# A change to a kernel

A Trainium2 kernel in raw Bass. Each change is traced through the code before it is run; then its result is given, and at the end why.

## The inputs

From the reference program:

~~~python
D_MODEL = 1024
BATCH = 1
SEQ = 2048
DEPTH = 2
CHUNK = 64
N_META = 16
Q_BLOCK = 128
N_MIXERS = 2
MLA_HEADS = 16
QK_NOPE = 64
QK_ROPE = 32
V_HEAD = 64
Q_LORA = 384
KV_LORA = 256
MLA_WIDTH = MLA_HEADS * V_HEAD
MLA_IN = Q_LORA + KV_LORA + QK_ROPE + MLA_WIDTH
ROPE_BASE = 10000.0
CONV_WIDTH = D_MODEL
CONV_K = 3
CONV_IN = 4 * CONV_WIDTH
DN_ALPHA = (2 * DEPTH) ** 0.25
DN_BETA = (8 * DEPTH) ** -0.25
N_MLA_LAYERS = (DEPTH + 1) // 2
N_CONV_LAYERS = DEPTH // 2
LN_EPS = 1e-5
RMS_EPS = 1e-6
NEG_INF = -1e30
kernel_name = 'chunked_mla_shortconv_deepnorm_trunk'
_drawn_inputs = setup_inputs
def setup_inputs(seed: int = 0) -> dict:
    key = jax.random.key(seed)
    ks = jax.random.split(key, 20)
    f32 = jnp.float32
    nrm = lambda k, shape, s: jax.random.normal(k, shape, f32) * s
    x = nrm(ks[0], (BATCH, SEQ, D_MODEL), 1.0)
    offset = jax.random.randint(ks[1], (BATCH, 1), 0, 8, dtype=jnp.int32) * CHUNK
    positions = (offset + jnp.arange(SEQ, dtype=jnp.int32)[None, :]).astype(jnp.int32)
    meta_tokens = nrm(ks[2], (N_META, D_MODEL), 1.0)
    ln_g = 1.0 + nrm(ks[3], (DEPTH, D_MODEL), 0.02)
    ln_b = nrm(ks[4], (DEPTH, D_MODEL), 0.02)
    mla_w_in = nrm(ks[5], (N_MLA_LAYERS, D_MODEL, MLA_IN), D_MODEL ** -0.5)
    mla_q_norm_g = 1.0 + nrm(ks[6], (N_MLA_LAYERS, Q_LORA), 0.02)
    mla_w_uq = nrm(ks[7], (N_MLA_LAYERS, Q_LORA, MLA_HEADS * (QK_NOPE + QK_ROPE)), Q_LORA ** -0.5)
    mla_kv_norm_g = 1.0 + nrm(ks[8], (N_MLA_LAYERS, KV_LORA), 0.02)
    mla_w_uk = nrm(ks[9], (N_MLA_LAYERS, KV_LORA, MLA_HEADS * QK_NOPE), KV_LORA ** -0.5)
    mla_w_uv = nrm(ks[10], (N_MLA_LAYERS, KV_LORA, MLA_HEADS * V_HEAD), KV_LORA ** -0.5 * DN_BETA)
    mla_w_o = nrm(ks[11], (N_MLA_LAYERS, MLA_WIDTH, D_MODEL), MLA_WIDTH ** -0.5 * DN_BETA)
    conv_w_in = nrm(ks[12], (N_CONV_LAYERS, D_MODEL, CONV_IN), D_MODEL ** -0.5)
    conv_w = nrm(ks[13], (N_CONV_LAYERS, CONV_K, CONV_WIDTH), CONV_K ** -0.5)
    conv_w_out = nrm(ks[14], (N_CONV_LAYERS, CONV_WIDTH, D_MODEL), CONV_WIDTH ** -0.5 * DN_BETA)
    return {'x': x, 'positions': positions, 'meta_tokens': meta_tokens,
            'ln_g': ln_g, 'ln_b': ln_b,
            'mla_w_in': mla_w_in, 'mla_q_norm_g': mla_q_norm_g, 'mla_w_uq': mla_w_uq,
            'mla_kv_norm_g': mla_kv_norm_g, 'mla_w_uk': mla_w_uk, 'mla_w_uv': mla_w_uv,
            'mla_w_o': mla_w_o,
            'conv_w_in': conv_w_in, 'conv_w': conv_w, 'conv_w_out': conv_w_out}
def setup_inputs(seed=0):
    import zlib
    import numpy as np
    out = dict(_drawn_inputs(seed))
    spreads = {}
    factors = {'meta_tokens': 8.0,
     'mla_w_in': 5.577,
     'mla_q_norm_g': 8.0,
     'mla_w_uq': 6.371,
     'mla_kv_norm_g': 8.0,
     'mla_w_uk': 6.791,
     'mla_w_uv': 5.574,
     'mla_w_o': 5.581}
    for name, (base, spread) in spreads.items():
        noise = np.random.default_rng([zlib.crc32(name.encode()), seed]).standard_normal(out[name].shape)
        drawn = base * np.exp(spread * noise) if base else spread * noise
        out[name] = __import__('jax').numpy.asarray(drawn.astype(out[name].dtype))
    for name, factor in factors.items():
        out[name] = (out[name] * factor).astype(out[name].dtype)
    return out
~~~

## The kernel

This version passes the check below. Parts that the changes do not touch are left out, as marked.

~~~python
import concourse.bass as bass
import numpy as np
from concourse import mybir
from collections import namedtuple
from contextlib import ExitStack
F32 = mybir.dt.float32
F32R = mybir.dt.float32r
I32 = mybir.dt.int32
ALU = mybir.AluOpType
ACT = mybir.ActivationFunctionType
AX = mybir.AxisListType.X
P = 128
D = 1024
KD = D // P
SEQ, META = 2048, 16
T = SEQ + META
PAD = P - META
TP = T + PAD
HEADS, NOPE, ROPE, VH = 16, 64, 32, 64
PAIRS = HEADS // 2
QL, KVL = 384, 256
KQ, KKV = QL // P, KVL // P
# ... lines 23 to 27 left out
HALF = 512
NT = SEQ // P
TURN = float(2 * np.pi)
TURN1 = 6.28125
TURN2 = float(np.float32(np.floor((TURN - TURN1) * 2**22) / 2**22))
TURN3 = TURN - TURN1 - TURN2
ROUND = 12582912.0
PI_BELOW = 3.1415925
# ... lines 36 to 38 left out
    return nc.tensor.matmul(out, w_lo, x_hi, start=False, stop=stop)
def round_hi(nc, out, x, zero):
    shape = list(x.shape)
    none = zero[:, 0:1] if len(shape) == 2 else zero[:, 0:1].rearrange("p (a b) -> p a b", b=1)
    return nc.gpsimd.tensor_tensor(out, x, none.to_broadcast(shape), ALU.add)
CA = 258
# ... lines 45 to 51 stand in the diff
def value_tiles(c):
    tiles = [(0, META)] + [(META + P * b, P) for b in range(SEQ // P)]
    return [(t0, n) for t0, n in tiles if c * CA < t0 + n <= c * CA + CA]
def outputs_of(kind, g):
    if kind == "z":
        return [("z", m, None, "ACT") for m in range(KD)]
    if g >= NCA:
# ... lines 59 to 62 left out
OUTS_OF = {(kind, g): [r for r, o in enumerate(OUTS) if o[:2] == (kind, g)] for kind, g in STEPS_P if kind != "p"}
TAKER = [o[5] for o in OUTS]
TAKEN = [TAKER[:r + 1].count(TAKER[r]) for r in range(len(OUTS))]
STAGE = 8
def stage_slots():
    slot, stores, after, at = [], [0] * STAGE, [], 0
    last, queries_stored = [None] * STAGE, []
    for o in OUTS:
        n = 2 if o[2] in "vr" else 1
        at = (at + n - 1) // n * n % STAGE
        used = range(at, at + n)
        after.append(sorted({last[s] for s in used if last[s] is not None}))
        for s in used:
            of = s if o[2] == "r" else at
# ... lines 77 to 81 left out
        at = (at + n) % STAGE
    return slot, after, [16 * n for n in stores], queries_stored
SLOT, SLOT_AFTER, STORED, QUERIES_STORED = stage_slots()
# ... lines 85 to 92 left out
    last, loads, free, value = [-1] * 4, [0] * 4, [], []
# ... lines 94 to 100 left out
PIECES_AT = {("p", 0): [("uk", 0), ("uk", 1)], ("o", 0): [("uv", 0), ("uv", 1)],
# ... lines 102 to 111 left out
def load_queries(sp, raw, h, queries, semaphore, parts=range(3)):
    qn_d, qc_d, qs_d = queries
    at = 32 * (h % 4)
    of = qn_d[h // 2, 64 * (h % 2):64 * (h % 2) + 64, :], qc_d[h // 4, at:at + 32, :], qs_d[h // 4, at:at + 32, :]
    for n in parts:
        sp.dma_start(raw[(0, 64, 96)[n]:(64, 96, P)[n], :], of[n]).then_inc(semaphore, 16)
def load_values(sp, raw_v, h, v_d, semaphore, parts=range(3)):
    cols = slice(h * VH, h * VH + VH)
    blocks = raw_v.rearrange("p (b d) -> p b d", d=VH)
    for n in parts:
        if n == 0:
            sp.dma_start(blocks[0:META, 0, :], v_d[0:META, cols]).then_inc(semaphore, 16)
        else:
            b = (n - 1) * (NT // 2)
            sp.dma_start(blocks[:, 1 + b:1 + b + NT // 2, :], v_d[META + P * b:META + P * b + T // 2 // P * P, cols].rearrange("(b p) c -> p b c", p=P)).then_inc(semaphore, 16)
def stage_p(nc, own, dram):
    x_a, w_x, w_uk, w_uv, w_uq, pos, rope_c, gains, ident_d, k_d, kr_d, v_d, queries, z_d = dram
    wx_hi, wx_lo, region, rot, stage = own.big_hi, own.big_lo, own.region, own.rot, own.stage
    work, small, w_raw = own.work, own.small, own.w_raw
    stored = own.stored
    with ExitStack() as ctx:
        sb = lambda n, s, d=F32: ctx.enter_context(nc.sbuf_tensor(n, s, d))
        sem = lambda n: ctx.enter_context(nc.semaphore(n))
        x_raw = own.x_raw.rearrange("p (k t) -> p k t", t=CA)
        x_hi, x_lo = sb("p_x_hi", [P, 2, KD, CA], F32R), sb("p_x_lo", [P, 2, KD, CA], F32R)
        means, g_sb, rc = own.means, own.gains, own.rope
# ... lines 138 to 149 stand in the diff
        consts_set, angle, sined = sem("p_consts_set"), sem("p_angle"), sem("p_sined")
# ... lines 151 to 157 stand in the diff
        LAST_P = 2 * NCA - 1
        tiles_of = lambda g: KKV if g < NCA else KQ
        copied_before = lambda g: KKV * min(g, NCA) + KQ * max(g - NCA, 0)
        latent_hi = lambda g: (region[:, LATENT:LATENT + KKV * T].rearrange("p (k t) -> p k t", t=T)[:, :, chunk_cols(g)] if g < NCA else
                               region[:, LATENT + g % 2 * KQ * CA:][:, 0:KQ * CA].rearrange("p (k t) -> p k t", t=CA))
        latent_lo = lambda g: (region[:, LATENT + KKV * T:LATENT + 2 * KKV * T].rearrange("p (k t) -> p k t", t=T)[:, :, chunk_cols(g)] if g < NCA else
                               region[:, LATENT + KKV * T + g % 2 * KQ * CA:][:, 0:KQ * CA].rearrange("p (k t) -> p k t", t=CA))
# ... lines 165 to 173 left out
                return region[:, UQ_AT[n] + lo * KQ * P:][:, 0:KQ * P]
            return region[:, ((2 * (name == "uv") + lo) * KKV + n) * D:][:, 0:D]
        def stage_of(r, rows=P):
            return stage[0:rows, SLOT[r] * CA:SLOT[r] * CA + (HALF if OUTS[r][2] == "v" else CA)]
        def bank_of(r, rows=P):
# ... lines 179 to 184 stand in the diff
            if g >= 2 and g - 2 <= LAST_P:
                eng.wait_ge(proj, 3 * (g - 2) + 3)
            elif g >= 2:
                eng.wait_ge(made, OUTS_OF["z", g - 2][-1] + 1)
        @block.sync
        def _(sp):
# ... lines 191 to 196 left out
            def load_x(g):
                sp.wait_ge(x_split, x_split_count(g - 1))
                sp.dma_start(x_raw[:, :, :], x_a[g % NCA]).then_inc(x_in, 16)
            def load_half_x0(n):
                sp.dma_start(x_raw[:, 4 * n:4 * n + 4, :], x_a[0, :, 4 * n:4 * n + 4, :]).then_inc(x0_in[n], 16)
            def store(r):
                kind, g, what, m, half, _ = OUTS[r]
                sp.wait_ge(taken[TAKER[r]], TAKEN[r])
                if what == "v":
                    t0, rows = value_tiles(g)[m]
                    to = v_d[t0:t0 + rows, half * HALF:half * HALF + HALF]
                else:
                    to = {"k": k_d, "q": queries[0], "r": queries[1], "z": z_d}[what][m, :, chunk_cols(g)]
# ... lines 210 to 223 stand in the diff
            load_piece(4)
            load_x(2)
            load_piece(5)
            load_piece(6)
# ... lines 228 to 238 stand in the diff
                        load_piece(next_piece)
                        next_piece += 1
                    continue
                if kind == "o" and g < LAST_P:
                    load_x(g + 3)
# ... lines 244 to 250 stand in the diff
                    sp.wait_ge(c_split, LAST_P + 1)
                    sp.dma_start(rot[64:96, :], kr_d).then_inc(first_in, 16)
                    for half in range(2):
                        sp.dma_start(rot[96 + 16 * half:112 + 16 * half, :], kr_d[16 - 16 * half:32 - 16 * half, :]).then_inc(first_in, 16)
                    sp.dma_start(rot[0:64, :], k_d[0, 0:64, :]).then_inc(first_in, 16)
                    load_values(sp, own.raw_v, 0, v_d, first_in)
                    sp.dma_start(own.ident[:, :], ident_d).then_inc(first_in, 16)
                if kind == "z" and g == QUERIES_IN:
                    sp.wait_ge(first_split, 2)
# ... lines 260 to 265 stand in the diff
                if g == LAST_P:
                    load_piece(next_piece)
                    next_piece += 1
            assert next_piece == len(PIECES), next_piece
        @block.gpsimd
        def _(pool):
            nc.gpsimd.memset(means[:, 0, :], 1.0 / KVL).then_inc(consts_set, 1)
            nc.gpsimd.memset(means[:, 1, :], 1.0 / QL).then_inc(consts_set, 1)
            steps = [0]
            def then(ins):
# ... lines 276 to 285 stand in the diff
                act.wait_ge(x_in, 16 * g)
                x_free(act, g)
                nc.scalar.activation(x_hi[:, g % 2], x_raw[:, :, :], ACT.Copy).then_inc(xh_done, 1)
            def split_weights(pieces):
                for name, n in pieces:
                    i = PIECE[name, n]
                    act.wait_ge(w_in[PIECES[i][2]], PIECE_IN[i])
                    if name == "uq":
                        act.wait_ge(made, OUTS_OF["o", NCA - 1][-1] + 1)
                    elif name == "x" and 8 <= n < 11:
                        act.wait_ge(proj, 3 * NCA)
                    elif name == "x" and n >= 11:
                        act.wait_ge(proj, 3 * (LAST_P + 1))
                    nc.scalar.activation(piece_to(i, 0), piece_raw(i), ACT.Copy).then_inc(w_hi_done, 1)
            def copies(g):
                for j in range(tiles_of(g)):
                    act.wait_ge(proj, 3 * g + j + 1)
# ... lines 303 to 312 stand in the diff
            def latent(g):
                act.wait_ge(normed, g + 1)
                nc.scalar.activation(latent_hi(g), craw[:, 0:tiles_of(g), :], ACT.Copy).then_inc(c_hi_done, 1)
# ... lines 316 to 323 stand in the diff
                act.wait_ge(x0_in[n], 16)
                nc.scalar.activation(x_hi[:, 0, 4 * n:4 * n + 4], x_raw[:, 4 * n:4 * n + 4, :], ACT.Copy).then_inc(xh_done, 1)
            def first_keys():
                act.wait_ge(first_in, FIRST_KEYS)
                act.wait_ge(made, OUTS_OF["o", LAST_P][-1] + 1)
                nc.scalar.activation(k_hi[:, 0, :], rot[:, :], ACT.Copy).then_inc(first_hi, 1)
                nc.scalar.activation(k_hi[64:P, 1, :], rot[64:P, :], ACT.Copy).then_inc(first_hi, 1)
            def first_queries():
                act.wait_ge(first_in, FIRST_KEYS + 48)
                nc.scalar.activation(q_hi[:, 0, :], rot[:, :], ACT.Copy).then_inc(first_hi, 1)
# ... lines 334 to 340 left out
            for kind, g in STEPS_P:
                if kind == "p":
                    if g == 0:
                        continue
                    if g == 1:
                        root(0)
                        split_x(2)
# ... lines 348 to 370 stand in the diff
                        take(r)
                    if kind == "o" and g < LAST_P:
                        root(g + 1)
                    for r in mine[1 if keys else 2:3 if keys else 4]:
                        take(r)
# ... lines 376 to 390 left out
        def _(pe):
            def bank_free(g, j):
                if g == 0:
                    return
                if g <= NCA and j == KKV:
                    pe.wait_ge(k_turned, 1 if g == 1 else g + 1)
# ... lines 397 to 406 left out
            def project(g, tiles=range(3)):
                if g:
                    pe.wait_ge(x_split, x_split_count(g))
                for j in tiles:
                    if g in (0, NCA):
                        pe.wait_ge(w_split, PIECE["x", j + 3 * (g >= NCA)] + 1)
# ... lines 413 to 472 left out
        def _(dve):
            steps = [0]
            def then(ins):
                steps[0] += 1
                ins.then_inc(dve_step, 1)
                dve.wait_ge(dve_step, steps[0])
            def split_x(g):
                dve.wait_ge(xh_done, x_hi_count(g))
                nc.vector.tensor_tensor(x_lo[:, g % 2], x_raw[:, :, :], x_hi[:, g % 2].bitcast(F32), ALU.subtract).then_inc(x_split, 1)
            def split_weights(pieces):
                for name, n in pieces:
                    i = PIECE[name, n]
                    dve.wait_ge(w_hi_done, i + 1)
                    nc.vector.tensor_tensor(piece_to(i, 1), piece_raw(i), piece_to(i, 0).bitcast(F32), ALU.subtract).then_inc(w_split, 1)
            def squares(g):
# ... lines 488 to 491 left out
                nc.vector.tensor_tensor(sq[:, 0:n, :], craw[:, 0:n, :], craw[:, 0:n, :], ALU.mult).then_inc(squared, 1)
            def keep_key():
                dve.wait_ge(proj, 3)
                dve.wait_ge(angle_step, 1)
                nc.vector.tensor_copy(kt, banks[:, 2, 0:CA]).then_inc(k_turned, 1)
# ... lines 497 to 514 stand in the diff
            def inverse(g):
                dve.wait_ge(rooted, g + 1)
                then(nc.vector.reciprocal(rt, rt))
            def newton(g):
                then(nc.vector.tensor_tensor(tmp, rt, rt, ALU.mult))
                then(nc.vector.tensor_tensor(tmp, tmp, ms, ALU.mult))
                then(nc.vector.tensor_scalar(tmp, tmp, -0.5, 1.5, ALU.mult, ALU.add))
                then(nc.vector.tensor_tensor(rt, rt, tmp, ALU.mult))
            def normalise(g):
                n, first = tiles_of(g), 0 if g < NCA else KKV
                for j in range(n):
                    last = nc.vector.scalar_tensor_tensor(craw[:, j, :], craw[:, j, :], g_sb[:, first + j:first + j + 1], rt, ALU.mult, ALU.mult)
                last.then_inc(normed, 1)
            def latent(g):
                dve.wait_ge(c_hi_done, g + 1)
# ... lines 530 to 537 stand in the diff
                            last = nc.vector.tensor_tensor(to[part:part + 64], bank_of(r)[part:part + 64], rot[table:table + 64, chunk_cols(OUTS[r][1])], ALU.mult)
                    last.then_inc(taken["DVE"], 1)
                else:
                    nc.vector.tensor_copy(stage_of(r), bank_of(r)).then_inc(taken["DVE"], 1)
            def split_half_x0(n):
                dve.wait_ge(xh_done, n + 1)
                part = slice(4 * n, 4 * n + 4)
                ins = nc.vector.tensor_tensor(x_lo[:, 0, part], x_raw[:, part, :], x_hi[:, 0, part].bitcast(F32), ALU.subtract)
                ins.then_inc(x_split, 1)
            def first_keys():
                dve.wait_ge(first_hi, 2)
                nc.vector.tensor_tensor(k_lo[:, 0, :], rot[:, :], k_hi[:, 0, :].bitcast(F32), ALU.subtract).then_inc(first_split, 1)
                nc.vector.tensor_tensor(k_lo[64:P, 1, :], rot[64:P, :], k_hi[64:P, 1, :].bitcast(F32), ALU.subtract).then_inc(first_split, 1)
            def first_queries():
                dve.wait_ge(first_hi, 3)
                nc.vector.tensor_tensor(q_lo[:, 0, :], rot[:, :], q_hi[:, 0, :].bitcast(F32), ALU.subtract).then_inc(first_split, 1)
# ... lines 554 to 562 left out
            for kind, g in STEPS_P:
                if kind == "p":
                    if g == 0:
                        continue
                    if g == 1:
                        mean_taken(0)
                        inverse(0)
                        newton(0)
                        normalise(0)
# ... lines 572 to 592 stand in the diff
                        then(nc.vector.tensor_scalar(rot[:, :], rot[:, :], SCALE, None, ALU.mult))
                    continue
                if kind == "z":
                    if g + 1 < 3 * NCA:
                        split_x(g + 1)
                    if g == KEYS_SPLIT:
# ... lines 599 to 602 left out
                mine = [r for r in OUTS_OF[kind, g] if TAKER[r] == "DVE"]
                chain = g < LAST_P
                extra = list(PIECES_AT.get((kind, g), ()))
                if g >= NCA:
# ... lines 607 to 613 left out
                    take(mine[1])
                    if chain:
                        newton(g + 1)
                        normalise(g + 1)
                    take(mine[2])
                    if chain:
                        latent(g + 1)
# ... lines 621 to 626 stand in the diff
                    take(r)
                if chain:
                    mean_taken(g + 1)
                for r in mine[first:first + 1]:
                    take(r)
                if chain:
                    inverse(g + 1)
# ... lines 634 to 651 left out
GROUND_P = 2 * P + KKV + KQ + 3
def own_memory(nc, ctx, outer, ident, ground, big_hi, big_lo):
    sb = lambda n, s, d=F32: ctx.enter_context(nc.sbuf_tensor(n, s, d))
    sem = lambda n: outer.enter_context(nc.semaphore(n))
# ... lines 656 to 658 left out
    rot, work, small, w_raw, x_raw, stage = (arena[:, sum(sizes[:n]):sum(sizes[:n + 1])] for n in range(6))
# ... lines 660 to 662 left out
    means, g_sb, rc = (ground[:, sum(sizes) + at:sum(sizes) + to] for at, to in ((0, 2 * P), (2 * P, 2 * P + KKV + KQ), (2 * P + KKV + KQ, GROUND_P)))
    return Own(region, big_hi, big_lo, rot, work, small, w_raw, x_raw, stage, means.rearrange("p (a c) -> p a c", c=P), g_sb, rc, ground[:, sum(sizes):], raw_v, o_b, o_t, p, ident,
               [sem(f"stored{i}") for i in range(STAGE)],
# ... lines 666 to 719 left out
    last = [letter for letter, late in zip(order, lagging) if late]
# ... lines 721 to 732 left out
def stage_b(nc, own, dram):
    k_d, v_d, queries, z_d, w_o, o_d, r_d, g_d = dram
    ident, wo_hi, wo_lo, raw, raw_v, p, o_b, o_t = own.ident, own.big_hi, own.big_lo, own.rot, own.raw_v, own.p, own.o_b, own.o_t
    stored = own.stored
    k_hi, k_lo, q_hi, q_lo = first_parts(own)
    raw_w = own.work[:, 0:D]
    with ExitStack() as ctx:
        sb = lambda n, s, d=F32: ctx.enter_context(nc.sbuf_tensor(n, s, d))
        sem = lambda n: ctx.enter_context(nc.semaphore(n))
# ... lines 742 to 766 left out
        half = lambda n: slice(64 * (n % 2), 64 * (n % 2) + 64)
# ... lines 768 to 774 left out
        def _(sp):
# ... lines 776 to 803 left out
            def sums(h):
                sp.wait_ge(r_done, h + 1)
                sp.dma_start(r_d[h:h + 1, META:T].rearrange("a (j p) -> p (a j)", p=P), r_sb[:, h % 2, 0:NT], allow_slow_non_contiguous=True).then_inc(r_out, 16)
                sp.dma_start(r_d[h:h + 1, 0:META].rearrange("a p -> p a"), r_sb[0:META, h % 2, NT:], allow_slow_non_contiguous=True).then_inc(r_out, 16)
            def last_sums():
                sp.wait_ge(r_copied, 1)
                sp.dma_start(r_d[HEADS - 1:HEADS, META:T].rearrange("a (j p) -> (a j) p", p=P), r_t[0:NT, :]).then_inc(r_out, 16)
# ... lines 811 to 818 left out
            def meta_sums():
                sp.wait_ge(r_out, 32 * HEADS)
                for e in range(2):
                    sp.dma_start(own.meta[64 * e:64 * e + 64, META_SUMS], r_d[HEADS - 2 + e:HEADS - 1 + e, 0:META].to_broadcast([64, META])).then_inc(own.meta_in, 16)
            def ungated(m):
                pair = m // 4
                if m == 0:
                    for s in range(STAGE):
                        sp.wait_ge(stored[s], STORED[s])
# ... lines 828 to 836 left out
                for e in range(2):
                    sp.dma_start(raw_gate[64 * e:64 * e + 64, 2], r_d[2 * pair + e:2 * pair + e + 1, gate_cols(m)].to_broadcast([64, GATE])).then_inc(gate_in, 16)
# ... lines 839 to 870 left out
        def _(pool):
# ... lines 872 to 881 left out
            for par in range(2):
                nc.gpsimd.tensor_tensor(v[:, par, 0, :], none, none, ALU.add).then_inc(sums_set, 1)
            def gate(m):
                pool.wait_ge(gate_in, 64 * (m + 1))
                nc.gpsimd.tensor_tensor(raw_gate[:, 1], raw_gate[:, 1], raw_gate[:, 2], ALU.mult).then_inc(weighted, 1)
                pool.wait_ge(weighted, m + 1)
                nc.gpsimd.tensor_tensor(raw_gate[:, 0], raw_gate[:, 0], raw_gate[:, 1], ALU.mult).then_inc(gated, 1)
                pool.wait_ge(gated, m + 1)
            def split_keys(h):
# ... lines 891 to 894 left out
                nc.gpsimd.tensor_tensor(k_lo[0:64, h % 2, :], raw[0:64, :], k_hi[0:64, h % 2, :].bitcast(F32), ALU.subtract).then_inc(k_split, 1)
                pool.wait_ge(k_split, h)
            def split_queries(h):
                pool.wait_ge(raw_in, queries_loaded(h))
                hi_then(round_hi(nc, q_hi[:, h % 2, :], raw[:, :], zero))
                nc.gpsimd.tensor_tensor(q_lo[:, h % 2, :], raw[:, :], q_hi[:, h % 2, :].bitcast(F32), ALU.subtract).then_inc(q_split, 1)
                pool.wait_ge(q_split, h)
            def split_values(h):
# ... lines 903 to 908 left out
                nc.gpsimd.tensor_tensor(v[:, h % 2, 1:, VH:], raw_v_blocks[:, 1:], v[:, h % 2, 1:, 0:VH].bitcast(F32), ALU.subtract).then_inc(v_split, 1)
                pool.wait_ge(v_split, h)
            def split_weights(k):
                pool.wait_ge(raw_v_in, 48 * (k + 1) + 16 * (k + 1))
                hi_then(round_hi(nc, wo_hi[:, k], raw_w, zero))
                nc.gpsimd.tensor_tensor(wo_lo[:, k], raw_w, wo_hi[:, k].bitcast(F32), ALU.subtract).then_inc(wo_split, 1)
                pool.wait_ge(wo_split, k + 1)
# ... lines 916 to 928 left out
        def _(act):
            act.wait_ge(sums_set, 4)
            nc.scalar.activation(v[:, 0, 1:, 0:VH], raw_v_blocks[:, 1:], ACT.Copy).then_inc(first_hi, 1)
            nc.scalar.activation(v[0:META, 0, 0, 0:VH], raw_v_blocks[0:META, 0], ACT.Copy).then_inc(first_hi, 1)
            for letter, n in SCALAR_STEPS:
                if letter == "E":
# ... lines 935 to 939 left out
                    if n == FIRST_STAGED:
                        for s in range(STAGE):
                            act.wait_ge(stored[s], STORED[s])
# ... lines 943 to 947 left out
                elif letter == "H":
                    if n == LAST_SUMS_AT:
                        act.wait_ge(r_turned, 1)
                        nc.scalar.activation(r_t, banks[0:NT + 1, 0, 0:P], ACT.Copy).then_inc(r_copied, 1)
# ... lines 952 to 957 left out
                    nc.scalar.activation(turned(pt_hi, g, u, nb)[:, :, tile_columns(u, j)], tb[:, n % 2, 0:nb, 0:rows], ACT.Copy).then_inc(pt_hi_done, 1)
                else:
                    w = unit_width(n)
                    act.wait_ge(pv_done, UNIT_ENDS[n] + 1)
                    nc.scalar.activation(o_b[half(n), 0:w], ob[64:P, 0:w], ACT.Copy).then_inc(o_copied, 1)
# ... lines 963 to 1014 left out
        def _(dve):
            steps = [0]
            def then(ins):
                steps[0] += 1
                ins.then_inc(dve_step, 1)
                dve.wait_ge(dve_step, steps[0])
# ... lines 1021 to 1129 left out
def stage_cde(nc, ident, ground, big, o_out, r_out, gate_out, meta, meta_in, dram):
    x_rows, og_d, o_d, z_d, r_d, ln, h_d, h_t_d, w_conv, taps_d, s_d, g_d, w_out, ln_e, out = dram
    wo_hi, wo_lo = (big[:, n * KD * D:(n + 1) * KD * D].rearrange("p (k c) -> p k c", c=D) for n in range(2))
    with ExitStack() as ctx:
        sb = lambda n, s, d=F32: ctx.enter_context(nc.sbuf_tensor(n, s, d))
        sem = lambda n: ctx.enter_context(nc.semaphore(n))
        part = lambda a, at, n: a[:, at:at + n]
        rows_first = sb("d_rows_first", [P, 4 * KH * WD], F32R)
        gt, g_tiles = sb("c_gt", [P, 4 * KD * P], F32R), sb("c_g", [P, 3 * KD * P], F32R)
        small, tiles = sb("c_small", [P, 9 * P]), sb("c_tiles", [P, 6 * D])
# ... lines 1140 to 1218 left out
        def _(sp):
# ... lines 1220 to 1354 left out
            for half in range(2):
                cols = slice(half * HALF, half * HALF + HALF)
# ... lines 1357 to 1361 left out
        def _(act):
# ... lines 1363 to 1370 left out
            def root(i):
                n = tokens(i)[1]
                act.wait_ge(var_done, i + 1)
                nc.scalar.activation(stats[0:n, i % 2, 15:16], stats[0:n, i % 2, 14:15], ACT.Sqrt).then_inc(rooted, 1)
# ... lines 1375 to 1501 left out
        def _(pe):
            def project(i):
                n = tokens(i)[1]
                pe.wait_ge(gt_split, 2 * i + 2)
                for half in range(2):
                    if i >= 2:
                        pe.wait_ge(y_done, 2 * (i - 2) + half + 1)
                    cols = slice(half * HALF, half * HALF + HALF)
# ... lines 1510 to 1513 left out
            def project_last(i):
                pe.wait_ge(gt_split, 2 * i + 2)
                pe.wait_ge(y_done, 2 * (i - 2) + 2)
                for k in range(KD):
                    for half in range(2):
                        cols = slice(half * HALF, half * HALF + HALF)
# ... lines 1520 to 1542 left out
            for n, m in DORDER:
# ... lines 1544 to 1563 left out
                for k in range(KH):
                    cols = slice(k * P, k * P + P)
# ... lines 1566 to 1586 left out
        def _(dve):
            steps = [0]
            def then(ins):
                steps[0] += 1
                ins.then_inc(dve_step, 1)
                dve.wait_ge(dve_step, steps[0])
            def gate(i):
                n = tokens(i)[1]
                dve.wait_ge(*raw_loaded(i))
                nc.vector.tensor_tensor(z_raw(i)[:, 0:n], z_raw(i)[:, 0:n], r_raw(i)[:, 0:n], ALU.mult).then_inc(weighted, 1)
                dve.wait_ge(weighted, i + 1)
                nc.vector.tensor_tensor(last_raw(i)[:, 0:n], last_raw(i)[:, 0:n], z_raw(i)[:, 0:n], ALU.mult).then_inc(gated, 1)
            def gate_lo(i):
                n = tokens(i)[1]
                dve.wait_ge(gt_hi_done, 2 * i + 1)
                nc.vector.tensor_tensor(gt_lo[:, i % 2, 0:KD - 1, 0:n], gated_raw(i)[:, :, 0:n], gt_hi[:, i % 2, 0:KD - 1, 0:n].bitcast(F32), ALU.subtract).then_inc(gt_split, 1)
                dve.wait_ge(gt_hi_done, 2 * i + 2)
                nc.vector.tensor_tensor(gt_lo[:, i % 2, KD - 1, 0:n], last_raw(i)[:, 0:n], gt_hi[:, i % 2, KD - 1, 0:n].bitcast(F32), ALU.subtract).then_inc(gt_split, 1)
            def residual(i):
# ... lines 1606 to 1610 left out
                for half in range(2):
                    cols = slice(half * HALF, half * HALF + HALF)
# ... lines 1613 to 1616 left out
                    nc.vector.scalar_tensor_tensor(y[i % 3][0:n, cols], rows[i % 3][0:n, cols], ALPHA, y_ps(i, half)[0:n], ALU.mult, ALU.add).then_inc(y_done, 1)
# ... lines 1618 to 1626 left out
            def sum_window(p, i):
# ... lines 1628 to 1636 left out
                nc.vector.tensor_tensor(to, a, b, ALU.subtract).then_inc(h_summed, 1)
# ... lines 1638 to 1652 left out
            def weights_lo(n, m):
                dve.wait_ge(w_hi_done, W_AT[n, m])
                nc.vector.tensor_tensor(w_lo[m], w_of(n, m), w_hi[m].bitcast(F32), ALU.subtract).then_inc(w_split, 1)
            def rows_lo(p, m):
                dve.wait_ge(h_hi_done, 7 * p + FIRST_USE.index(m) + 1)
                nc.vector.tensor_tensor(h_lo[m], h_of(m), h_hi[m].bitcast(F32), ALU.subtract).then_inc(h_split, 1)
            def make_c11(n):
# ... lines 1660 to 1666 left out
                nc.vector.tensor_tensor((gate_b if n % 2 else cu)[:, first], u[:, 0], bank(n, 2), ALU.add).then_inc(c11, 1)
            def make_c22(n):
                dve.wait_ge(made, MADE_AT[n, 5])
                dve.wait_ge(u_copied, 3 * n + 3)
                nc.vector.tensor_tensor(s[:, second] if n % 2 else u[:, 2], u[:, 2], bank(n, 5), ALU.add).then_inc(c22, 1)
            def make_c12(n):
                dve.wait_ge(made, MADE_AT[n, 3])
                nc.vector.tensor_tensor((gate_b if n % 2 else cu)[:, second], u[:, 1], bank(n, 3), ALU.add).then_inc(c12, 1)
            def make_cu(n, half):
                if half == 0:
                    dve.wait_ge(made, MADE_AT[n, 4])
                    dve.wait_ge(c11, n + 1)
                    nc.vector.tensor_tensor(cu[:, first], cu[:, first], bank(n, 4), ALU.mult).then_inc(cu_made, 1)
                else:
                    dve.wait_ge(c22, n + 1)
                    dve.wait_ge(c12, n + 1)
                    nc.vector.tensor_tensor(cu[:, second], cu[:, second], u[:, 2], ALU.mult).then_inc(cu_made, 1)
            def convolve(q):
# ... lines 1685 to 1687 left out
                for i in (1, 2):
                    nc.vector.scalar_tensor_tensor(to, cu[:, i:i + DSTEP], tap(q, i), to, ALU.mult, ALU.add).then_inc(tapped, 1)
                    dve.wait_ge(tapped, 2 * q + i)
            def gate_out_of(q):
                to = y_d[:, q % 2]
                dve.wait_ge(c12, 2 * q + 2)
                nc.vector.tensor_tensor(to, to, gate_b[:, 2:], ALU.mult).then_inc(d_gated, 1)
                dve.wait_ge(d_gated, q + 1)
                dve.wait_ge(silued, 2 * q + 2)
                nc.vector.tensor_tensor(to, to, s[:, 2:], ALU.mult).then_inc(g_made, 1)
            def later_lo(i, par):
                dve.wait_ge(e_gt_hi_done, i * 2 + (par + 1))
                nc.vector.tensor_tensor(e_gt_lo[:, par], later_gt[par], e_gt_hi[:, par].bitcast(F32), ALU.subtract).then_inc(e_gt_split, 1)
            def later_weights_lo(piece):
                k, half = LATER_PIECES[piece]
                dve.wait_ge(e_w_hi_done, piece + 1)
                nc.vector.tensor_tensor(e_lo[piece], later_w[:, k, half * HALF:half * HALF + HALF], e_hi[piece].bitcast(F32), ALU.subtract).then_inc(e_w_split, 1)
            def later_norm(i, par, last=False):
# ... lines 1706 to 1713 left out
                for half in range(2):
                    cols = slice(half * HALF, half * HALF + HALF)
                    dve.wait_ge(e_wo_done, t * 2 + (half + 5))
                    nc.vector.scalar_tensor_tensor(e_y[:, par, cols], e_rows[:, par, cols], ALPHA, e_ps(par, half), ALU.mult, ALU.add).then_inc(e_y_done, 1)
# ... lines 1718 to 1721 left out
                if last:
                    for half in range(2):
                        cols = slice(half * HALF, half * HALF + HALF)
# ... lines 1725 to 1805 left out
def lay_out(x, positions, meta_tokens, ln_g, ln_b, mla_w_in, mla_q_norm_g, mla_w_uq, mla_kv_norm_g,
            mla_w_uk, mla_w_uv, mla_w_o, conv_w_in, conv_w, conv_w_out):
    f32 = np.float32
    own = np.ascontiguousarray
    h = np.concatenate([meta_tokens, x[0]], 0)
    h_t = own(h.T).reshape(KD, P, T)
    w_in = mla_w_in[0]
    kr = w_in[:, QL + KVL:QL + KVL + ROPE]
    swapped = lambda w: np.concatenate([w[..., ROPE // 2:], w[..., :ROPE // 2]], -1)
# ... lines 1815 to 1825 stand in the diff
    return {
        "x_a": own(h_t.reshape(KD, P, NCA, CA).transpose(2, 1, 0, 3)),
        "w_x": own(w_x.reshape(KD, P, 14, P).transpose(2, 1, 0, 3)).reshape(14, P, KD * P),
        "pos": own(np.concatenate([np.arange(-META, 0, dtype=positions.dtype), positions[0]])[None]),
        "rope_c": rope_c,
        "gains": own(np.concatenate([mla_kv_norm_g[0].reshape(KKV, P).T, mla_q_norm_g[0].reshape(KQ, P).T], 1)),
        "ident": np.eye(P, dtype=f32),
# ... lines 1833 to 1841 left out
def program(nc, ins, out):
    scratch = lambda n, s: nc.dram_tensor(n, s, F32, kind="Internal").ap()
    k_d, kr_d, v_d, z_d = scratch("keys", [PAIRS, P, T]), scratch("rope_keys", [ROPE, T]), scratch("values", [T, D]), scratch("gates", [KD, P, T])
# ... lines 1845 to 1848 left out
    with ExitStack() as ctx:
        ident = ctx.enter_context(nc.sbuf_tensor("identity", [P, P], F32))
        ground = ctx.enter_context(nc.sbuf_tensor("ground", [P, GROUND], F32))
# ... lines 1852 to 1860 left out
def kernel(**inputs):
# ... lines 1862 to 1865 left out
    ins = {n: nc.dram_tensor(n, a.shape, mybir.dt.from_np(a.dtype), kind="ExternalInput").ap() for n, a in arrays.items()}
# ... lines 1867 to 1870 left out
~~~

## The check

Each version is built for the chip and then run in the instruction-level simulator with its race detector on. The run must end, and the outputs must be finite and agree with the reference within bounds. A version can fail by a data race, a semaphore race, a deadlock, NaN or inf, wrong values, a read of memory that it has not written, or a refusal by the build. The simulator fills memory that was never written with NaN and refuses most reads of bytes that still belong to an earlier tile.

## Change 1, to the kernel above

~~~diff
--- before.py
+++ after.py
@@ -45,7 +45,7 @@
 NCA = T // CA
 STEPS_P = [("p", 0)] + [s for g in range(2 * NCA - 1) for s in (("p", g + 1), ("o", g))] + \
           [("o", 2 * NCA - 1)] + [("z", g) for g in range(2 * NCA, 3 * NCA)]
-HALF_T = T // 2
+QUARTER = T // 4
 QT = HEADS * (NOPE + ROPE) // P
 def chunk_cols(g):
     return slice(g % NCA * CA, g % NCA * CA + CA)
@@ -138,12 +138,14 @@
         banks = ctx.enter_context(nc.psum_tensor("p_banks", [P, 8, HALF], F32))
         craw, sq = (work[:, n * KQ * CA:(n + 1) * KQ * CA].rearrange("p (k t) -> p k t", t=CA) for n in range(2))
         ms, rt, tmp, kt, ksh, krs = (small[:, n * CA:n * CA + CA] for n in range(6))
-        ppos = small[:, 0:4 * CA].bitcast(I32)
-        ang, turns = stage[:, 0:HALF_T], stage[:, HALF_T:T]
+        ppos = small[:, 0:QUARTER].bitcast(I32)
+        ang, turns, turned_by = (rot[:, n * QUARTER:(n + 1) * QUARTER] for n in range(3))
+        sines, minus_sines = (stage[:, (2 + n) * QUARTER:(3 + n) * QUARTER] for n in range(2))
         k_hi, k_lo, q_hi, q_lo = first_parts(own)
         uk_hi, uk_lo = region[:, 0:KKV * D], region[:, KKV * D:2 * KKV * D]
         const_in, x_in = sem("p_const_in"), sem("p_x_in")
         x0_in, rot_doubled = [sem(f"p_x0_in{i}") for i in range(2)], sem("p_rot_doubled")
+        rot_first, rot_rest = sem("p_rot_first"), sem("p_rot_rest")
         first_in, first_hi, first_split = (sem("p_first_" + n) for n in ("in", "hi", "split"))
         x_hi_count = x_split_count = lambda g: g + 2
         w_in, w_hi_done, w_split = [sem(f"p_w_in{i}") for i in range(4)], sem("p_w_hi_done"), sem("p_w_split")
@@ -151,7 +153,7 @@
         xh_done, x_split = sem("p_xh_done"), sem("p_x_split")
         proj, c_taken, squared, mean, ms_done, rooted = (sem("p_" + n) for n in ("proj", "c_taken", "squared", "mean", "ms_done", "rooted"))
         normed, c_hi_done, c_split = sem("p_normed"), sem("p_c_hi_done"), sem("p_c_split")
-        k_turned, k_shifted, k_sum, kr_out = sem("p_k_turned"), sem("p_k_shifted"), sem("p_k_sum"), sem("p_kr_out")
+        k_turned, k_sum, kr_out = sem("p_k_turned"), sem("p_k_sum"), [sem(f"p_kr_out{i}") for i in range(2)]
         made, taken = sem("p_made"), {"ACT": sem("p_taken_act"), "DVE": sem("p_taken_dve")}
         dve_step, angle_step = sem("p_dve_step"), sem("p_angle_step")
         block = ctx.enter_context(nc.Block())
@@ -179,6 +181,12 @@
             return banks[0:rows, 4 + r % 4, 0:HALF if OUTS[r][2] == "v" else CA]
         def sines_of(r):
             return stage[:, (SLOT[r] + 1) * CA:(SLOT[r] + 2) * CA]
+        def stage_free(eng, r):
+            if 4 <= r < STAGE:
+                eng.wait_ge(rot_first, 64)
+                eng.wait_ge(rot_rest, 192)
+            for s, n in SLOT_AFTER[r]:
+                eng.wait_ge(stored[s], n)
         def rows_of(r):
             return value_tiles(OUTS[r][1])[OUTS[r][3]][1] if OUTS[r][2] == "v" else P
         def x_free(eng, g):
@@ -210,14 +218,22 @@
                 sp.dma_start(to, stage_of(r, rows_of(r))).then_inc(stored[SLOT[r]], 16)
                 if what == "r":
                     sp.dma_start(queries[2][m, :, chunk_cols(g)], sines_of(r)).then_inc(stored[SLOT[r] + 1], 16)
+            def turn_tables(n, landed):
+                cols = slice(n * QUARTER, (n + 1) * QUARTER)
+                cos, sin, minus_sin = sines[32 * n:32 * n + 16, :], sines[32 * n + 16:32 * n + 32, :], minus_sines[32 * n + 16:32 * n + 32, :]
+                for at, table in ((0, cos), (16, cos), (64, sin), (80, minus_sin)):
+                    sp.dma_start(rot[at:at + 16, cols], table).then_inc(landed, 16)
+            def store_key(c):
+                sp.wait_ge(k_sum, c + 1)
+                sp.dma_start(kr_d[:, chunk_cols(c)], krs[32 * (c % 2):32 * (c % 2) + 32, :]).then_inc(kr_out[c % 2], 16)
             load_half_x0(0)
             load_piece(0)
             load_half_x0(1)
             sp.dma_start(rc[:, :], rope_c).then_inc(const_in, 16)
             sp.dma_start(g_sb[:, :], gains).then_inc(const_in, 16)
             load_piece(1)
-            for half in range(2):
-                sp.dma_start(ppos[64 * half:64 * half + 64, :], pos[:, half * HALF_T:half * HALF_T + HALF_T].to_broadcast([64, HALF_T])).then_inc(const_in, 16)
+            for n in range(4):
+                sp.dma_start(ppos[32 * n:32 * n + 32, :], pos[:, n * QUARTER:(n + 1) * QUARTER].to_broadcast([32, QUARTER])).then_inc(const_in, 16)
             load_piece(2)
             load_x(1)
             load_piece(3)
@@ -228,11 +244,16 @@
             next_piece = 7
             for kind, g in STEPS_P:
                 if kind == "p":
-                    for c in {0: (), 1: (0, 1)}.get(g, (g,) if g < NCA else ()):
-                        sp.wait_ge(k_sum, c + 1)
-                        sp.dma_start(kr_d[:, chunk_cols(c)], krs[0:32, :]).then_inc(kr_out, 16)
+                    if g == 1:
+                        sp.wait_ge(sined, 2)
+                        turn_tables(0, rot_first)
+                        for n in range(1, 4):
+                            turn_tables(n, rot_rest)
+                    if 2 <= g < NCA:
+                        store_key(g)
                     if g == 2:
-                        sp.wait_ge(sined, 4)
+                        sp.wait_ge(rot_first, 64)
+                        sp.wait_ge(rot_rest, 192)
                         sp.dma_start(rot[32:64, :], rot[0:32, :]).then_inc(rot_doubled, 16)
                         sp.dma_start(rot[96:P, :], rot[64:96, :]).then_inc(rot_doubled, 16)
                     for i in range(LOADS_AT.get((kind, g), 0)):
@@ -244,7 +265,8 @@
                 if kind == "z" and g + 2 < 3 * NCA:
                     load_x(g + 2)
                 if kind == "z" and g == KEYS_IN:
-                    sp.wait_ge(kr_out, 16 * NCA)
+                    for n in range(2):
+                        sp.wait_ge(kr_out[n], 16 * (NCA // 2))
                     for s in range(STAGE):
                         sp.wait_ge(stored[s], QUERIES_STORED[s])
                     sp.wait_ge(taken["DVE"], TAKEN[OUTS_OF["o", LAST_P][-1]])
@@ -260,6 +282,9 @@
                     load_queries(sp, rot, 0, queries, first_in)
                 for n, r in enumerate(OUTS_OF[kind, g]):
                     store(r)
+                    if kind == "o" and g == 0 and n == PAIRS - 1:
+                        store_key(0)
+                        store_key(1)
                     if n < LOADS_AT.get((kind, g), 0) and g != LAST_P:
                         load_piece(next_piece)
                         next_piece += 1
@@ -276,10 +301,18 @@
                 steps[0] += 1
                 ins.then_inc(angle_step, 1)
                 pool.wait_ge(angle_step, steps[0])
-            pool.wait_ge(const_in, 64)
+            pool.wait_ge(const_in, 96)
             then(nc.gpsimd.tensor_scalar(ang, ppos, float(META), rc[:, 0:1], ALU.add, ALU.mult))
             then(nc.gpsimd.tensor_scalar(turns, ang, 1 / TURN, rc[:, 1:2], ALU.mult, ALU.add))
             then(nc.gpsimd.tensor_scalar(turns, turns, ROUND, -ROUND, ALU.add, ALU.add))
+            for part in (TURN1, TURN2, TURN3):
+                then(nc.gpsimd.tensor_scalar(turned_by, turns, -part, None, ALU.mult))
+                then(nc.gpsimd.tensor_tensor(ang, ang, turned_by, ALU.add))
+            then(nc.gpsimd.tensor_scalar(ang, ang, rc[:, 2:3], None, ALU.add))
+            then(nc.gpsimd.tensor_scalar(turns, ang, 1 / TURN, ROUND, ALU.mult, ALU.add))
+            then(nc.gpsimd.tensor_scalar(turns, turns, -ROUND, -TURN, ALU.add, ALU.mult))
+            then(nc.gpsimd.tensor_tensor(ang, ang, turns, ALU.add))
+            nc.gpsimd.tensor_scalar(ang, ang, PI_BELOW, -PI_BELOW, ALU.min, ALU.max).then_inc(angle, 1)
         @block.scalar
         def _(act):
             def split_x(g):
@@ -303,10 +336,6 @@
                     if j == 0 and g:
                         act.wait_ge(c_split, g)
                     nc.scalar.activation(craw[:, j, :], banks[:, j, 0:CA], ACT.Copy).then_inc(c_taken, 1)
-            def shift_key(g):
-                if g < NCA:
-                    act.wait_ge(k_turned, g + 2)
-                    nc.scalar.activation(ksh[0:32, :], kt[64:96, :], ACT.Copy).then_inc(k_shifted, 1)
             def root(g):
                 act.wait_ge(ms_done, g + 1)
                 nc.scalar.activation(rt, ms, ACT.Sqrt).then_inc(rooted, 1)
@@ -316,8 +345,7 @@
             def take(r):
                 rows = rows_of(r)
                 act.wait_ge(made, r + 1)
-                for s, n in SLOT_AFTER[r]:
-                    act.wait_ge(stored[s], n)
+                stage_free(act, r)
                 nc.scalar.activation(stage_of(r, rows), bank_of(r, rows), ACT.Silu if OUTS[r][2] == "z" else ACT.Copy,
                                      scale=SCALE if OUTS[r][2] == "q" else 1.0).then_inc(taken["ACT"], 1)
             def split_half_x0(n):
@@ -348,23 +376,29 @@
                         latent(0)
                         copies(1)
                         act.wait_ge(angle, 1)
-                        for half in range(2):
-                            for part in range(2):
-                                nc.scalar.activation(rot[64 * part:64 * part + 32, half * HALF_T:half * HALF_T + HALF_T],
-                                                     ang[64 * half + 32 * part:64 * half + 32 * part + 32, :], ACT.Sin).then_inc(sined, 1)
-                        shift_key(0)
-                        shift_key(1)
+                        nc.scalar.activation(sines, ang, ACT.Sin).then_inc(sined, 1)
+                        nc.scalar.activation(minus_sines, ang, ACT.Sin, scale=-1.0).then_inc(sined, 1)
                         continue
                     split_x(g + 1)
                     split_weights(PIECES_AT.get((kind, g), ()))
                     copies(g)
-                    shift_key(g)
                 else:
                     mine = [r for r in OUTS_OF[kind, g] if TAKER[r] == "ACT"]
                     extra = list(PIECES_AT.get((kind, g), ()))
                     if kind == "z" and g + 1 < 3 * NCA:
                         split_x(g + 1)
                     keys = g < NCA
+                    if (kind, g) == ("o", 0):
+                        take(mine[0])
+                        root(1)
+                        take(mine[1])
+                        split_weights(extra)
+                        for r in mine[2:4]:
+                            take(r)
+                        latent(1)
+                        for r in mine[4:]:
+                            take(r)
+                        continue
                     if g == NCA:
                         split_weights(extra)
                     for r in mine[0:1 if keys else 2]:
@@ -497,18 +531,19 @@
             def rotate_key(g):
                 dve.wait_ge(proj, 3 * g + 3)
                 of = kt if g == 0 else banks[:, 2, 0:CA]
+                dve.wait_ge(rot_first, 64)
                 if g == 0:
-                    dve.wait_ge(sined, 4)
                     dve.wait_ge(k_turned, 1)
                 else:
                     dve.wait_ge(k_sum, g)
-                for part in (0, 64):
-                    last = nc.vector.tensor_tensor(kt[part:part + 32, :], of[part:part + 32], rot[part:part + 32, chunk_cols(g)], ALU.mult)
-                last.then_inc(k_turned, 1)
-                dve.wait_ge(k_shifted, g + 1)
-                if g:
-                    dve.wait_ge(kr_out, 16 * g)
-                nc.vector.tensor_tensor(krs[0:32, :], kt[0:32, :], ksh[0:32, :], ALU.subtract).then_inc(k_sum, 1)
+                if g >= 2:
+                    dve.wait_ge(rot_rest, 192)
+                nc.vector.tensor_tensor(kt[0:32, :], of[0:32], rot[0:32, chunk_cols(g)], ALU.mult)
+                nc.vector.tensor_tensor(ksh[0:32, :], of[64:96], rot[64:96, chunk_cols(g)], ALU.mult).then_inc(k_turned, 1)
+                dve.wait_ge(k_turned, g + 2)
+                if g >= 2:
+                    dve.wait_ge(kr_out[g % 2], 16 * (g // 2))
+                nc.vector.tensor_tensor(krs[32 * (g % 2):32 * (g % 2) + 32, :], kt[0:32, :], ksh[0:32, :], ALU.subtract).then_inc(k_sum, 1)
             def mean_taken(g):
                 dve.wait_ge(mean, g + 1)
                 nc.vector.tensor_scalar(ms, banks[:, 3, 0:CA], RMS_EPS, None, ALU.add).then_inc(ms_done, 1)
@@ -530,8 +565,7 @@
                 nc.vector.tensor_tensor(latent_lo(g), craw[:, 0:tiles_of(g), :], latent_hi(g).bitcast(F32), ALU.subtract).then_inc(c_split, 1)
             def take(r):
                 dve.wait_ge(made, r + 1)
-                for s, n in SLOT_AFTER[r]:
-                    dve.wait_ge(stored[s], n)
+                stage_free(dve, r)
                 if OUTS[r][2] == "r":
                     for table, to in ((0, stage_of(r)), (64, sines_of(r))):
                         for part in (0, 64):
@@ -572,21 +606,11 @@
                         latent(0)
                         squares(1)
                         split_x(2)
-                        dve.wait_ge(angle_step, 3)
-                        for part in (TURN1, TURN2, TURN3):
-                            then(nc.vector.scalar_tensor_tensor(ang, turns, -part, ang, ALU.mult, ALU.add))
-                        then(nc.vector.tensor_scalar(ang, ang, rc[:, 2:3], None, ALU.add))
-                        then(nc.vector.tensor_scalar(turns, ang, 1 / TURN, ROUND, ALU.mult, ALU.add))
-                        then(nc.vector.tensor_scalar(turns, turns, -ROUND, -TURN, ALU.add, ALU.mult))
-                        then(nc.vector.tensor_tensor(ang, ang, turns, ALU.add))
-                        nc.vector.tensor_scalar(ang, ang, PI_BELOW, -PI_BELOW, ALU.min, ALU.max).then_inc(angle, 1)
                     else:
                         split_x(g + 1)
                         split_weights(PIECES_AT.get((kind, g), ()))
                         squares(g)
-                    if g == 1:
-                        rotate_key(0)
-                    if g < NCA:
+                    if 2 <= g < NCA:
                         rotate_key(g)
                     if g == NCA:
                         dve.wait_ge(rot_doubled, 32)
@@ -621,6 +645,20 @@
                     take(mine[3])
                     if g > NCA:
                         split_weights(extra)
+                    continue
+                if g == 0:
+                    take(mine[0])
+                    mean_taken(1)
+                    take(mine[1])
+                    inverse(1)
+                    split_weights(extra)
+                    newton(1)
+                    take(mine[2])
+                    normalise(1)
+                    take(mine[3])
+                    latent(1)
+                    rotate_key(0)
+                    rotate_key(1)
                     continue
                 first = 1
                 for r in mine[0:first]:
@@ -1815,11 +1853,10 @@
     w_x = np.concatenate([w_in[:, QL:QL + KVL], kr, kr, swapped(kr), swapped(kr), w_in[:, :QL], w_in[:, QL + KVL + ROPE:]], 1)
     half = np.power(f32(10000.0), -np.arange(0, ROPE, 2, dtype=f32) / f32(ROPE))
     rope_c = np.zeros((P, 3), f32)
-    for at in (0, 64):
+    for at in range(0, P, 32):
         rope_c[at:at + 32, 0] = np.concatenate([half, half])
-        rope_c[at + 32:at + 64, 0] = np.concatenate([half, -half])
-        rope_c[at:at + 32, 1] = 0.25
-        rope_c[at:at + 32, 2] = np.pi / 2
+        rope_c[at:at + 16, 1] = 0.25
+        rope_c[at:at + 16, 2] = np.pi / 2
     uq = mla_w_uq[0].reshape(KQ, P, HEADS, NOPE + ROPE)
     nope, rope = uq[..., :NOPE].reshape(KQ, P, PAIRS, P), uq[..., NOPE:].reshape(KQ, P, HEADS // 4, P)
     uq = np.stack([rope[:, :, n // 3] if n % 3 == 2 else nope[:, :, n // 3 * 2 + n % 3] for n in range(QT)])
~~~

### Trace

1. The diff, in order.
   - `QUARTER = T // 4` = 516 replaces `HALF_T`.
   - `ppos` becomes small[:, 0:516]. `ang`, `turns`, `turned_by` move to rot columns 0, 516, 1032. `sines`, `minus_sines` take stage columns 1032:1548 and 1548:2064.
   - New semaphores `rot_first`, `rot_rest`, and a pair `kr_out`; `k_shifted` goes.
   - `stage_free` guards r = 4..7.
   - SP: four position loads, `turn_tables`, `store_key`.
   - Pool takes over the angle reduction.
   - ACT: two Sin instructions, `shift_key` gone, own order for ("o", 0).
   - DVE: new `rotate_key`, keys 0 and 1 moved to the end of ("o", 0).
   - `rope_c` repeats every 32 partitions.

2. Loads and the Pool chain. `const_in` receives rc, gains and four position DMAs: 6 × 16 = 96, matching `pool.wait_ge(const_in, 96)`. Partitions 32n..32n+31 hold quarter n. `ppos` covers `ms` and `rt` (columns 0:258, 258:516). Can DVE write `ms` before Pool has read `ppos`? `keep_key` still has `dve.wait_ge(angle_step, 1)`, and `angle_step` 1 is the first instruction of Pool's chain, the only reader of `ppos`. `keep_key` also produces k_turned 1; its call is in left-out lines, but key 0 needs it before bank 2 is reused by `project(1)`. ACT writes `rt` only after `ms_done`. The same wait carries the gains load to DVE.

3. Pool operands are all SBUF: `tensor_scalar` and `tensor_tensor`, no PSUM. The Trainium skill's GPSIMD page warns that consecutive Pool instructions do not order different Q7 cores; here every step but the last goes through `then`, which waits on `angle_step`, and the last increments `angle`. The product by TURN1 and TURN2 is exact (turns up to about 410, nine bits; TURN2 has 13 bits), so splitting the fused form costs no material precision.

4. Table values. Rows 0..15 of each block have phase 0.25 turn and π/2, so Sin gives cos; rows 16..31 give sin. Old rot rows 0..31 were cos for both halves; rows 64..79 sin(θ), 80..95 sin(−θ). `((0, cos), (16, cos), (64, sin), (80, minus_sin))` reproduces that, with `scale=-1.0` supplying the sign inside the clamped range. Column block n comes from partition block 32n, agreeing with the loads.

5. Overlap of `ang` with rot. `turn_tables(0)` writes rot columns 0:516, over `ang`. SP waits `sined` ≥ 2, both Sin reads complete. Quarters 1 and 2 overwrite `turns` and `turned_by`; their last Pool uses precede `angle`, which ACT waited for before Sin. `rot_first` gets 4 × 16 = 64, `rot_rest` 12 × 16 = 192, both waited at their full totals, so no partial count can satisfy them.

6. Overlap of sines with stage. Columns 1032..2063 are slots 4..7 (4 × 258 = 1032). The first outputs of ("o", 0) are the eight k tiles, as `n == PAIRS - 1` expects, so r = 4..7 take those slots first. `stage_free` makes the taker wait 64 and 192, after every table DMA has read. r = 8 and later reach those slots through `SLOT_AFTER` and `stored`, behind stores that follow the guarded takes. r = 0..3 use columns 0..1031, which the sines do not touch.

7. `rotate_key`. g = 0: in `kt[0:32]` with rot[0:32], then `kt[64:96]` with rot[64:96] into ksh[0:32]. The two SBUF inputs start in the same quadrant each time, so the skill's VectorE hang condition is not entered. For g ≥ 1 only one input is PSUM. The subtraction reads kt[0:32] and ksh[0:32], also one quadrant. Does the first multiply land before the subtract? It has no increment, but the in-order second instruction's `k_turned` is waited at g + 2: keep 1, key 0 → 2, key 1 → 3. Keys 0 and 1 use columns 0:258 and 258:516, exactly quarter 0; g ≥ 2 waits `rot_rest`. The wait on `k_sum` g keeps key g from overwriting kt and ksh early.

8. krs and `kr_out`. Rows alternate 0:32, 32:64. g = 2 waits kr_out[0] ≥ 16 (store 0); g = 3 waits kr_out[1] ≥ 16; g = 7 waits kr_out[1] ≥ 48 (stores 1, 3, 5). The end waits 64 on each, four stores each. Every later store to a parity is issued only after that DVE wait through `k_sum`, so an increment cannot be mistaken.

9. Does ("o", 0) deadlock? SP at n = 7 waits `k_sum` 1 and 2 with stores 0..7 already issued. There are 12 outputs: 8 keys and, for chunk 0, two value tiles (rows 16 and 128) times two halves. A value uses two slots, so r = 8..11 need slots 0..7 freed by stores 0..7, which precede the block. DVE: take, mean, take, inverse (needs ACT `root(1)` after its first take), split (needs ACT split after its second), newton, take, normalise, take, latent (needs ACT `latent(1)`, which follows four ACT takes and `normed`). ACT's later takes come after. No wait points backwards.
   Four DVE takes leave eight to ACT, `mine[4:]` sweeping the rest; the TAKER assignment is left out, but the indices `mine[0..3]` are consistent with DVE taking half the keys.

10. Bank 2. `project(2)` waits k_turned 3, now produced at the end of DVE's ("o", 0). PE's step order is left out; in STEPS_P order, p2 follows o0, and DVE's rotation needs no p2 matmul. `project(1)` needs only k_turned 1, from `keep_key`. So the delay closes if PE follows STEPS_P; the printed lines show nothing contrary.

11. Doubling: SP at g = 2 waits both table semaphores, then copies rot[0:32] and rot[64:96]. Key rotations only read those rows; the stale angle rows 32..63 and 96..127 are overwritten before DVE, after `rot_doubled` 32, scales rot. SP's `store_key(2)` precedes this and needs only DVE's p2 work, whose x chunk 3 was requested at o0.

12. Forecast. Riskiest is the reuse of stage slots 4..7 as sine tables, closed by the two waits in `stage_free`; next is the later `k_turned` 3, resting on PE's unprinted order. No printed line leaves an access unordered or a count short, so a pass is expected.

Verdict before the run: it passes the check (chance of passing: 81 in 100).

### Result

The version passed the check. It also gave the right result on a Trainium2 chip.

## Why change 1 passed

A near version failed with a semaphore race:

~~~text
SemaphoreRace: DVE (I-6436) waits for semaphore $145 p_kr_out >= 16, which can be met by SP (I-112) (incremented it to 16) and also by SP (I-114) (incremented it to 32): on hardware the wait may pass after either.
~~~

From that version to this one:

~~~diff
--- before.py
+++ after.py
@@ -154,5 +154,5 @@
         proj, c_taken, squared, mean, ms_done, rooted = (sem("p_" + n) for n in ("proj", "c_taken", "squared", "mean", "ms_done", "rooted"))
         normed, c_hi_done, c_split = sem("p_normed"), sem("p_c_hi_done"), sem("p_c_split")
-        k_turned, k_sum, kr_out = sem("p_k_turned"), sem("p_k_sum"), sem("p_kr_out")
+        k_turned, k_sum, kr_out = sem("p_k_turned"), sem("p_k_sum"), [sem(f"p_kr_out{i}") for i in range(2)]
         made, taken = sem("p_made"), {"ACT": sem("p_taken_act"), "DVE": sem("p_taken_dve")}
         dve_step, angle_step = sem("p_dve_step"), sem("p_angle_step")
@@ -226,5 +226,5 @@
             def store_key(c):
                 sp.wait_ge(k_sum, c + 1)
-                sp.dma_start(kr_d[:, chunk_cols(c)], krs[32 * (c % 2):32 * (c % 2) + 32, :]).then_inc(kr_out, 16)
+                sp.dma_start(kr_d[:, chunk_cols(c)], krs[32 * (c % 2):32 * (c % 2) + 32, :]).then_inc(kr_out[c % 2], 16)
             load_half_x0(0)
             load_piece(0)
@@ -266,5 +266,6 @@
                     load_x(g + 2)
                 if kind == "z" and g == KEYS_IN:
-                    sp.wait_ge(kr_out, 16 * NCA)
+                    for n in range(2):
+                        sp.wait_ge(kr_out[n], 16 * (NCA // 2))
                     for s in range(STAGE):
                         sp.wait_ge(stored[s], QUERIES_STORED[s])
@@ -542,5 +543,5 @@
                 dve.wait_ge(k_turned, g + 2)
                 if g >= 2:
-                    dve.wait_ge(kr_out, 16 * (g - 1))
+                    dve.wait_ge(kr_out[g % 2], 16 * (g // 2))
                 nc.vector.tensor_tensor(krs[32 * (g % 2):32 * (g % 2) + 32, :], kt[0:32, :], ksh[0:32, :], ALU.subtract).then_inc(k_sum, 1)
             def mean_taken(g):
~~~

The tightest point is the reuse of `krs`. `store_key(0)` and `store_key(1)` are issued back to back at `n == PAIRS - 1`, so both stores can be in flight when `rotate_key(2)` rewrites rows 0:32, which store 0 reads.

In the near version both stores increment one `p_kr_out`, and DVE waits `16 * (g - 1)` = 16 at g = 2. The message says that wait can be met by SP I-112 or by SP I-114. These are stores 0 and 1: only `store_key` increments `p_kr_out`, and 16 and 32 are its first two counts. If increments of store 1 fill part of that count, key 2 may overwrite rows that store 0 is still reading on another engine.

The passing line is `dve.wait_ge(kr_out[g % 2], 16 * (g // 2))`. At g = 2 it needs 16 on `kr_out[0]`, where only store 0 has been issued: `store_key(2)` waits `k_sum` 3, which follows that DVE wait. At g = 7 it needs 48, from stores 1, 3 and 5.

The rule comes from the message, and the Trainium skill's DMA page agrees: two DMAs in flight on one semaphore can fill each other's count, so a wait that counts only one of them needs that one on its own semaphore. The kernel before the change used one semaphore safely: `dve.wait_ge(kr_out, 16 * g)` stood before every `krs` write after the first, so only one key store was in flight. The near version on a chip: not run.

The trace in hindsight. The forecast was right. Step 8 decided it: it recounts 16, 16 and 48, and shows through `k_sum` that later stores of a parity are issued only after the DVE wait. Step 12 ranked the stage slots as riskiest, though the near version broke at `kr_out`.

Step 3 is false in "turns up to about 410": the largest position is 7 × 64 + 2047 = 2495, plus 16 is 2511, and 2511 / 2π is about 400. Nine bits still hold, so the exactness argument stands.

Steps 2, 6, 9 and 10 lean on left-out lines: the call of `keep_key`, `outputs_of`, TAKER and PE's order. The run settles that these give no deadlock or race in the simulator; the chip run gave the right result.

To carry over. When a change lets two DMA stores be in flight where one was before, check that each wait guarding a buffer half counts the stores of that half, and that every increment it does not count is ordered after the wait or after the increments it counts.
